# A change to a kernel

A Trainium2 kernel in raw Bass. Each change is traced through the code before it is run; then its result is given, and at the end why.

## The inputs

From the reference program:

~~~python
D_MODEL = 1024
BATCH = 1
SEQ = 256
DEPTH = 1
HEAD_DIM = 64
NSA_HEADS = D_MODEL // 128
NSA_KV_HEADS = 2
NSA_GROUP = NSA_HEADS // NSA_KV_HEADS
CMP_LEN = 32
CMP_STRIDE = 16
CMP_HIDDEN = 4 * HEAD_DIM
SLC_BLOCK = 64
SLC_TOPN = 16
WINDOW = 512
Q_BLOCK = 128
NSA_BRANCHES = 3
POOL_WINDOWS = (2, 4, 8, 16)
POOL_WIDTH = D_MODEL // 4
POOL_GROUP_DIM = POOL_WIDTH // 4
CONV_WIDTH = D_MODEL // 4
CONV_K = 3
N_BRANCHES = 3
NSA_Q_DIM = NSA_HEADS * HEAD_DIM
NSA_KV_DIM = 6 * NSA_KV_HEADS * HEAD_DIM
NSA_GATE_DIM = NSA_HEADS * NSA_BRANCHES
MERGE_GATE_DIM = N_BRANCHES * D_MODEL
IN_SIZES = (NSA_Q_DIM, NSA_KV_DIM, NSA_GATE_DIM, POOL_WIDTH, CONV_WIDTH, CONV_WIDTH, CONV_WIDTH, MERGE_GATE_DIM)
IN_DIM = NSA_Q_DIM + NSA_KV_DIM + NSA_GATE_DIM + POOL_WIDTH + 3 * CONV_WIDTH + MERGE_GATE_DIM
N_EXPERT_GROUPS = 4
EXPERTS_PER_GROUP = 8
N_EXPERTS = N_EXPERT_GROUPS * EXPERTS_PER_GROUP
EXPERT_TOP_K = 2
D_EXPERT = D_MODEL // 4
RMS_EPS = 1e-6
NEG_INF = -1e30
def setup_inputs(seed: int = 0) -> dict:
    key = jax.random.key(seed)
    ks = jax.random.split(key, 24)
    nrm = lambda k, shape, s: jax.random.normal(k, shape, jnp.float32) * s
    L, D = DEPTH, D_MODEL
    return {
        'x': nrm(ks[0], (BATCH, SEQ, D), 1.0),
        'norm1_g': 1.0 + nrm(ks[1], (L, D), 0.02),
        'w_in': nrm(ks[2], (L, D, IN_DIM), D ** -0.5),
        'cmp_pe': nrm(ks[3], (L, 2, CMP_LEN, HEAD_DIM), 0.1),
        'cmp_w1': nrm(ks[4], (L, 2, CMP_LEN * HEAD_DIM, CMP_HIDDEN), (CMP_LEN * HEAD_DIM) ** -0.5),
        'cmp_w2': nrm(ks[5], (L, 2, CMP_HIDDEN, HEAD_DIM), CMP_HIDDEN ** -0.5),
        'w_nsa_proj': nrm(ks[6], (L, NSA_Q_DIM, D), NSA_Q_DIM ** -0.5),
        'pool_w': nrm(ks[7], (L, len(POOL_WINDOWS), POOL_GROUP_DIM, POOL_GROUP_DIM), POOL_GROUP_DIM ** -0.5),
        'pool_scale': 1.0 + nrm(ks[8], (L, POOL_WIDTH), 0.02),
        'w_pool_proj': nrm(ks[9], (L, POOL_WIDTH, D), POOL_WIDTH ** -0.5),
        'conv_w': nrm(ks[10], (L, CONV_K, CONV_WIDTH), CONV_K ** -0.5),
        'w_conv_proj': nrm(ks[11], (L, CONV_WIDTH, D), CONV_WIDTH ** -0.5),
        'w_o': nrm(ks[12], (L, D, D), D ** -0.5),
        'norm2_g': 1.0 + nrm(ks[13], (L, D), 0.02),
        'router_group_w': nrm(ks[14], (L, D, N_EXPERT_GROUPS), D ** -0.5),
        'router_group_b': nrm(ks[15], (L, N_EXPERT_GROUPS), 0.01),
        'router_expert_w': nrm(ks[16], (L, D, N_EXPERTS), D ** -0.5),
        'router_expert_b': nrm(ks[17], (L, N_EXPERTS), 0.01),
        'expert_w1': nrm(ks[18], (L, N_EXPERTS, D, D_EXPERT), D ** -0.5),
        'expert_w3': nrm(ks[19], (L, N_EXPERTS, D, D_EXPERT), D ** -0.5),
        'expert_w2': nrm(ks[20], (L, N_EXPERTS, D_EXPERT, D), D_EXPERT ** -0.5),
        'final_norm_g': 1.0 + nrm(ks[21], (D,), 0.02),
    }
def setup_inputs(seed=0):
    import zlib
    import numpy as np
    out = dict(_drawn_inputs(seed))
    spreads = {}
    factors = {'pool_scale': 4.603,
     'router_group_b': 48.552,
     'router_expert_b': 28.335,
     'final_norm_g': 7.575,
     'cmp_pe': 5.253,
     'norm2_g': 3.387}
    for name, (base, spread) in spreads.items():
        noise = np.random.default_rng([zlib.crc32(name.encode()), seed]).standard_normal(out[name].shape)
        drawn = base * np.exp(spread * noise) if base else spread * noise
        out[name] = __import__('jax').numpy.asarray(drawn.astype(out[name].dtype))
    for name, factor in factors.items():
        out[name] = (out[name] * factor).astype(out[name].dtype)
    return out
~~~

## The kernel

This version passes the check below. Parts that the changes do not touch are left out, as marked.

~~~python
from contextlib import ExitStack
import concourse.bass as bass
from concourse import mybir
ALU = mybir.AluOpType
ACT = mybir.ActivationFunctionType
AX = mybir.AxisListType
F32 = mybir.dt.float32
F32R = mybir.dt.float32r
I32 = mybir.dt.int32
P = 128
D = 1024
T = 256
NT = T // P
KT = D // P
HD = 64
HEADS = 8
KVG = 2
REP = HEADS // KVG
CMP_LEN, CMP_STRIDE = 32, 16
NCMP = T // CMP_STRIDE - CMP_LEN // CMP_STRIDE + 1
POOL_WINDOWS = (2, 4, 8, 16)
PAD = 16
CONV_K = 3
GROUPS, PER_GROUP = 4, 8
NE = GROUPS * PER_GROUP
ROWS = 1 + GROUPS
RC = ROWS * PER_GROUP
HID = D // 4
HT = HID // P
QC = D // 4
NQT = D // QC
CAP = 32
EB = P // CAP
NB = NE // EB
EPS = 1e-6
NEG = -1e30
SLOT = 2048
SLOTS = 24
SINGLES = 6
GATES = HEADS * 3
GELU_C = 0.7978845608028654
(CH_Q, CH_KV, CH_VG, CH_CK, CH_UH, CH_CV, CH_BC, CH_MG) = range(8)
N_G, N_LOOP = 6, 4
CH_NSA = CH_MG + N_G
CH_WO = CH_NSA + 1
N_CHUNKS = CH_WO + 2
VGC = 2 * P + GATES
HALF = D // 2
PROJ = 2 * HALF
SPLITS = [n for n in range(N_CHUNKS) if n not in (CH_CK, CH_CV)]
SLOT_CMP = 0
SLOT_FREE = 4
SLOT_PROJ, SLOT_PROJHI, SLOT_MIX = 7, 8, 9
SET_A, SET_B = 10, 14
SLOT_XLO, SLOT_MERGED, SLOT_O, SLOT_XHI = 18, 19, 20, 21
SLOT_ATT, SLOT_Q = 22, 23
AT = [*range(SLOTS), *range(SLOTS)]
CHUNK_SET = {n: (SET_A, SET_B)[i % 2] for i, n in enumerate(SPLITS)}
NQ1 = KT
NQ2 = NQT
NQ = NQ1 + NQ2
ROUND = 4
NC = ROUND * NQ
ECHUNK = EB * 2 * HID
MAXPASS = T // CAP
HELD = {s: [c for c in range(NC) if AT[c] == s] for s in range(SLOTS)}
def turn(c):
    return HELD[AT[c]].index(c)
def earlier(c):
    return HELD[AT[c]][turn(c) - 1] - (NC if turn(c) == 0 else 0)
PR_G1 = 0
PR_PS = PR_G1 + KT
PR_CW = PR_PS + 2
PR_PE = PR_CW + 2 * CONV_K
PR_G2 = PR_PE + CMP_LEN
PR_N = PR_G2 + KT
K_ID = 0
K_TRI = K_ID + P
K_ONE = K_TRI + P
K_IOTA = K_ONE + P
K_SL = K_IOTA + CAP
K_RK = K_SL + HEADS
K_FOLD = K_RK + PER_GROUP
K_CAP = K_FOLD + 32
K_FOLD2 = K_CAP + MAXPASS
K_CB = K_FOLD2 + RC
K_DIST = K_CB + NT * HEADS * 16
K_CM = K_DIST + 3 * P
K_IC = K_CM + NT * 16
K_N = K_IC + 2 * T
TAKEN = 1024.0
GIVEN = 16
def build(nc, x, params, consts, front, projs, small, wgrp, vecs, routerw, routerb, experts, out):
    with ExitStack() as ctx:
        start = {}
        def sb(name, shape, dt=F32):
            start[name] = (nc.sbuf_base + 31) // 32 * 32
            return ctx.enter_context(nc.sbuf_tensor(name, shape, dt))
        def over(name, shape, base, at=0):
            return nc.alloc_sbuf_tensor_at(name, shape, F32, offset=start[base] + 4 * at)
        def sem(name):
            return ctx.enter_context(nc.semaphore(name))
        bank = [ctx.enter_context(nc.psum_tensor(f"bank{i}", [P, 512], F32)) for i in range(8)]
        h = sb("h", [P, NT, D])
        con = sb("con", [P, K_DIST])
        prm = sb("prm", [P, PR_N])
        ring = sb("ring", [P, SLOTS, SLOT])
        stat = sb("stat", [P, 64])
        part = {s: over(f"part{s}", [P, SLOT], "ring", s * SLOT) for s in range(SET_A, SET_B + 4)}
# ... lines 110 to 147 left out
        PL = PAD + T
# ... lines 149 to 201 left out
        cmask = conf[:, K_CM - K_DIST:K_CM - K_DIST + NT * 16].rearrange("p (t c) -> p t c", c=16)
        icnt = conf[:, K_IC - K_DIST:K_N - K_DIST].rearrange("p (a t) -> p a t", a=2)
        rk8 = con[:, K_RK:K_RK + PER_GROUP]
        fold = con[:, K_FOLD:K_FOLD + 32]
        fold2 = con[:, K_FOLD2:K_FOLD2 + RC]
        steps_of_cap = con[:, K_CAP:K_CAP + MAXPASS]
        x_in = [sem(f"x_in{t}") for t in range(NT)]
        ident_in = sem("ident_in")
        con_in = sem("con_in")
        prm_in = sem("prm_in")
        small_in = sem("small_in")
        vec_in = sem("vec_in")
        first_in = [sem(f"first_in{half}") for half in range(2)]
        chunk_in = {s: sem(f"chunk_in{s}") for s in (0, 1, 2, 3, *range(SET_A, SET_B + 4, 2))}
        proj_in = [sem(f"proj_in{i}") for i in range(2)]
        expert_in = [sem(f"expert_in{i}") for i in range(SLOTS // 2)]
        last_in = sem("last_in")
        single_in = sem("single_in")
        expert_used = sem("expert_used")
        passes_done = sem("passes_done")
        out_done = sem("out_done")
        dve_step = sem("dve_step")
        zeros_set = sem("zeros_set")
        ssq_done = sem("ssq_done")
        rstd_done = sem("rstd_done")
        pool_step = sem("pool_step")
        warm_done = sem("warm_done")
        hi_done = sem("hi_done")
        split_done = sem("split_done")
        scaled = sem("scaled")
        xhi_done = sem("xhi_done")
# ... lines 233 to 329 left out
        def rows(ap):
            return ap.rearrange("p (r e) -> p r e", e=PER_GROUP)
        def of_tile(ap):
            return ap.rearrange("p (t r) -> p t r", t=NT)
        def per_row(ap):
            return ap.unsqueeze(2).to_broadcast([P, NT * ROWS, PER_GROUP])
        def flat(ap):
            n = len(ap.shape) - 1
            names = ["a", "b", "c", "d"][:n]
            return ap.rearrange(f"p {' '.join(names)} -> p ({' '.join(names)})") if n > 1 else ap
        def slot(n, half):
            return (CH_CK, CH_CV).index(n) * 2 + half if n in (CH_CK, CH_CV) else CHUNK_SET[n] + 2 * half
        def raw(n, half):
            return ring[:, slot(n, half)]
        def low(n, half):
            return part[slot(n, half)]
        def high(n, half):
            return part[slot(n, half) + 1]
        def before(n):
            return [m for m in range(n) if slot(m, 0) == slot(n, 0)]
        def splits(n, half):
            return 4 * (half + 1) if n == CH_Q else 8 + 2 * (SPLITS.index(n) - 1) + half + 1
        def q_pair(half, pair):
            return [w[:, 512 * pair:512 * (pair + 1)] for w in (raw(CH_Q, half), high(CH_Q, half), low(CH_Q, half))]
        def floats(n):
            return KT // 2 * VGC if n == CH_VG else SLOT
        def proj(i):
            return ring[:, SLOT_PROJ, (i % 2) * PROJ:(i % 2 + 1) * PROJ]
        def landed(eng, n, half):
            eng.wait_ge(chunk_in[slot(n, half)], 16 * (len(before(n)) + 1))
        def have_high(act, n, half):
            landed(act, n, half)
            c = floats(n)
            nc.scalar.copy(high(n, half)[:, 0:c].bitcast(F32R), raw(n, half)[:, 0:c]).then_inc(hi_done, 1)
        def have_low(dve, n, half):
            c = floats(n)
            dve.wait_ge(hi_done, splits(n, half))
            nc.vector.tensor_tensor(low(n, half)[:, 0:c].bitcast(F32R), raw(n, half)[:, 0:c], high(n, half)[:, 0:c], ALU.subtract).then_inc(split_done, 1)
        def xT(k):
            return bank[(0, 1, 2, 3, 6, 7, 5, 5)[k]][:, (k == 7) * T:((k == 7) + 1) * T]
        def second_out(qt, rows):
            return bank[(0, 3)[qt % 2]][rows, 0:QC]
        def summed(t, qt):
            c = t * QC if qt > 1 else qt * QC
            return bank[4 + t if qt < 2 else 4 + qt][:, c:c + QC]
        block = ctx.enter_context(nc.Block())
        @block.sync
        def _(sp):
# ... lines 378 to 381 left out
                            CH_UH: ((u_full, 1), (h_full, 1)), CH_CV: ((hidp_full, 3), (hidp_full, 4)),
                            CH_BC: ((b_full, 1), (c_full, 1)),
                            CH_NSA: ((y_full, 2 * N_LOOP + NT), (y_full, 2 * N_G))}
            for i in range(N_G):
                last_product[CH_MG + i] = ((g_used, i + 1), (g_full, NT * (i + 1)))
            def front_chunk(n, half):
                if before(n):
                    sp.wait_ge(*last_product[before(n)[-1]][half])
                c = floats(n)
                sp.dma_start(raw(n, half)[:, 0:c], front[n, half, :, 0:c]).then_inc(chunk_in[slot(n, half)], 16)
            def projections(i):
                if i >= 2:
                    sp.wait_ge(y_full, NT * (i - 1))
                sp.dma_start(proj(i), projs[i]).then_inc(proj_in[i % 2], 16)
            def single(c):
                return experts[c // NQ, c % NQ // 2, :, c % 2 * ECHUNK:(c % 2 + 1) * ECHUNK]
            def slots_of(c):
                return ring[:, AT[c]:AT[c] + 2].rearrange("p s c -> p (s c)")
            def early(first, end):
                for c in range(first, end):
                    sp.dma_start(ring[:, c], single(c)).then_inc(expert_in[c // 2], 16)
            sp.dma_start(ident, consts[:, K_ID:K_ID + P]).then_inc(ident_in, 16)
            pieces = front.rearrange("n h p c -> n h (p c)")[CH_Q].rearrange("h (q p c) -> h q p c", q=2, p=P)
            for half in range(2):
                for q, sem_in in ((0, first_in[half]), (1, chunk_in[slot(CH_Q, half)])):
                    sp.dma_start(raw(CH_Q, half)[:, 1024 * q:1024 * (q + 1)], pieces[half, q]).then_inc(sem_in, 16)
            sp.dma_start(con[:, P:], consts[:, P:K_DIST]).then_inc(con_in, 16)
            sp.dma_start(conf[:], consts[:, K_DIST:]).then_inc(con_in, 16)
            front_chunk(CH_KV, 0)
            front_chunk(CH_KV, 1)
            front_chunk(CH_CK, 0)
            front_chunk(CH_CK, 1)
            front_chunk(CH_VG, 0)
            front_chunk(CH_VG, 1)
            front_chunk(CH_CV, 0)
            front_chunk(CH_CV, 1)
# ... lines 418 to 449 left out
            sp.wait_ge(pc_done, 1)
            early(SLOT_Q, SLOTS)
            front_chunk(CH_WO, 0)
            front_chunk(CH_WO, 1)
            sp.wait_ge(oT_done, 2)
            early(SLOT_O, SLOT_XHI)
            front_chunk(CH_WO + 1, 0)
            front_chunk(CH_WO + 1, 1)
            sp.wait_ge(y_full, 2 * N_G)
            early(SLOT_ATT, SLOT_Q)
            sp.wait_ge(wo_used, 1)
            early(SET_A, SET_A + 2)
            sp.wait_ge(tr_full, 2 * NT)
            early(SLOT_MERGED, SLOT_O)
            sp.wait_ge(wo_used, 2)
            early(SET_A + 2, SET_B)
            sp.wait_ge(wo_used, 3)
            early(SET_B, SET_B + 2)
            sp.wait_ge(wo_full, 4)
            early(SET_B + 2, SLOT_MERGED)
            early(SLOT_XHI, SLOT_ATT)
            for c in range(SLOTS, SLOTS + SINGLES):
                sp.wait_ge(expert_used, GIVEN + earlier(c) + 1)
                sp.dma_start(ring[:, AT[c]], single(c)).then_inc(expert_in[AT[c] // 2] if c % 2 else single_in, 16)
            for c in range(SLOTS + SINGLES, NC - 2, 2):
                sp.wait_ge(expert_used, GIVEN + earlier(c + 1) + 1)
                sp.dma_start(slots_of(c), experts[c // NQ, c % NQ // 2]).then_inc(expert_in[AT[c] // 2], 16)
            for c, sem_in in ((NC - 2, expert_in[AT[NC - 2] // 2]), (NC - 1, last_in)):
                sp.wait_ge(expert_used, GIVEN + earlier(c) + 1)
                sp.dma_start(ring[:, AT[c]], single(c)).then_inc(sem_in, 16)
            sp.wait_ge(passes_done, 1)
            passes = sp.value_load(npass[0:1, 0:1], min_val=1, max_val=MAXPASS)
            rounds = experts.rearrange("(r b) q p c -> r b q p c", b=ROUND)
            with sp.Fori(1, passes * (NB // ROUND)) as r:
                for c in range(0, NC - 2, 2):
                    sp.wait_ge(expert_used, r * NC + (GIVEN + earlier(c + 1) + 1))
                    sp.dma_start(slots_of(c), rounds[bass.ds(r % (NB // ROUND), 1), c // NQ, c % NQ // 2]
                                 .rearrange("o p c -> (o p) c")).then_inc(expert_in[AT[c] // 2], 16)
                for c, sem_in in ((NC - 2, expert_in[AT[NC - 2] // 2]), (NC - 1, last_in)):
                    sp.wait_ge(expert_used, r * NC + (GIVEN + earlier(c) + 1))
                    sp.dma_start(ring[:, AT[c]], rounds[bass.ds(r % (NB // ROUND), 1), c // NQ, c % NQ // 2, :, c % 2 * ECHUNK:(c % 2 + 1) * ECHUNK]
                                 .rearrange("o p c -> (o p) c")).then_inc(sem_in, 16)
            sp.wait_ge(expert_used, passes * (NC * NB // ROUND) + (GIVEN - NQ + 2))
            sp.dma_start(fing[:], vecs.to_broadcast([P, D])).then_inc(vec_in, 16)
            for half, t in ((0, 0), (0, 1), (1, 0)):
                c = slice(half * HALF, (half + 1) * HALF)
                sp.wait_ge((dve_fin, act_fin)[t], half + 1)
                sp.dma_start(out[t * P:(t + 1) * P, c], fin[:, t, c]).then_inc(out_done, 16)
            sp.wait_ge(out_done, 16 * 2 * NT)
        @block.gpsimd
        def _(pool):
            nc.gpsimd.memset(upad[:, :, 0:PAD], 0.0).then_inc(zeros_set, 1)
            nc.gpsimd.memset(s2[:, :, 0:PAD], 0.0).then_inc(zeros_set, 1)
            nc.gpsimd.memset(s4[:, :, 0:PAD], 0.0).then_inc(zeros_set, 1)
            nc.gpsimd.memset(zpad[:, :, 0:2], 0.0).then_inc(zeros_set, 1)
            nc.gpsimd.memset(hidT[:], 0.0).then_inc(zeros_set, 1)
# ... lines 506 to 511 left out
            def step(ins):
                steps[0] += 1
                ins.then_inc(pool_step, 1)
                pool.wait_ge(pool_step, steps[0])
            def rstd(col, done):
                nc.gpsimd.tensor_tensor(stat[:, col + 2:col + 4], stat[:, col:col + 2], stat[:, 32:34], ALU.pow).then_inc(done, 1)
            def half_means(first, col, before, done):
                pool.wait_ge(ssq_done, before + NT)
                step(nc.gpsimd.tensor_scalar(stat[:, col:col + 2], stat[:, first:first + 2], EPS, None, ALU.add))
                pool.wait_ge(ssq_done, before + 2 * NT)
                step(nc.gpsimd.tensor_tensor(stat[:, col:col + 2], stat[:, col:col + 2], stat[:, first + 2:first + 4], ALU.add))
                rstd(col, done)
# ... lines 524 to 550 left out
        def _(act):
# ... lines 552 to 561 left out
            def q_high(half, pair):
                if pair < 2:
                    act.wait_ge(first_in[half], 16)
                else:
                    landed(act, CH_Q, half)
                r, hi, lo = q_pair(half, pair)
                nc.scalar.copy(hi.bitcast(F32R), r).then_inc(hi_done, 1)
            def x_high(k):
                act.wait_ge(xT_full, k + 1 if k < 6 else KT)
                nc.scalar.activation(xhi[:, k].bitcast(F32R), xT(k), ACT.Copy,
                                     scale=prm[:, PR_G1 + k:PR_G1 + k + 1]).then_inc(xhi_done, 1)
# ... lines 573 to 616 left out
            def projection_high(i):
                act.wait_ge(proj_in[i % 2], 16 * (i // 2 + 1))
                if i >= 2:
                    act.wait_ge(y_full, NT * (i - 1))
                nc.scalar.copy(projhi[:, i % 2].bitcast(F32R), proj(i)).then_inc(projhi_done, 1)
            projection_high(0)
            def exps(n):
                u = n % 4
                act.wait_ge(s_max, n + 1)
                if n >= 2:
                    act.wait_ge(pT_full, n - 1)
                nc.scalar.activation(sP[:, u % 2, 0:P], sS[:, u % 2, 0:P], ACT.Exp,
                                     bias=smx[:, u % 2, 0:1], accum_out=ssum[:, u, 0:1])
                nc.scalar.activation(sP[:, u % 2, P:3 * P], sS[:, u % 2, P:3 * P], ACT.Exp,
                                     bias=smx[:, u % 2, 1:2], accum_out=ssum[:, u, 1:2]).then_inc(p_done, 1)
            def take_pT(n):
                act.wait_ge(pT_full, n + 1)
                if n >= 2:
                    act.wait_ge(pv_full, n // 2)
                nc.scalar.copy(sPT[n % 2], bank[6][:, 0:3 * P]).then_inc(pT_done, 1)
            def gate_tanh(n, t):
                act.wait_ge(g_full, NT * n + t + 1)
                if n == N_G - 1:
                    act.wait_ge(pv_full, 2 * N_LOOP)
                elif n > 0:
                    act.wait_ge(merge_done, NT * (n - 1) + t + 1)
                else:
                    act.wait_ge(conv_done, 1)
                dst = gates[t + (NT if n == N_G - 1 else 0)]
                nc.scalar.activation(dst, bank[t][:], ACT.Tanh, scale=0.5).then_inc(g_done, 1)
            for i in range(N_LOOP):
# ... lines 648 to 684 left out
            def merged_high(a, t):
                act.wait_ge(tr_full, NT * a + t + 1)
                nc.scalar.copy(mhi[:, 4 * a:4 * a + 4, t * P:(t + 1) * P].bitcast(F32R),
                               bank[(6, 4)[a] + t][:].rearrange("p (k q) -> p k q", q=P)).then_inc(mhi_done, 1)
# ... lines 689 to 695 left out
            def square(n):
                t, half = n % 2, n // 2
                act.wait_ge(h_done, n + 1)
                nc.scalar.activation(bank[n][:], h[:, t, half * 512:(half + 1) * 512], ACT.Square,
                                     scale=D ** -0.5, accum_out=stat[:, 4 + n:5 + n]).then_inc(ssq_done, 1)
            def h2T_part(n):
                act.wait_ge(h2T_full, n + 1)
                nc.scalar.copy(h2T[n], bank[4 + n][:]).then_inc(h2T_done[n // 2], 1)
# ... lines 704 to 715 left out
            def gathered_copy(b):
                act.wait_ge(xg_full, b * 2 + 2)
                for k in range(4):
                    ins = nc.scalar.activation(xgT[:, k], bank[2][:, k * P:(k + 1) * P], ACT.Copy, scale=prm[:, PR_G2 + k:PR_G2 + k + 1])
                ins.then_inc(xg0_done, 1)
            def hidden(after):
                act.wait_ge(hid1_full, after)
                act.wait_ge(cmb_done, after)
                nc.scalar.activation(sl1, bank[0][:, 0:HID], ACT.Silu, scale=rslot).then_inc(silu_done, 1)
                act.wait_ge(hT_full, after)
                nc.scalar.copy(flat(hT), bank[1][:, 0:HT * P]).then_inc(hT_done, 1)
            def second_copy(after, qt):
                act.wait_ge(ye_full, after * NQT + (qt + 1))
                nc.scalar.copy(yN[:, qt * QC:(qt + 1) * QC], second_out(qt, slice(0, P))).then_inc(yn_done, 1)
# ... lines 730 to 741 left out
            def last_square(n, t):
                qt, b = ((1, bank[4 + t][:]), (2, bank[6][:, t * QC:(t + 1) * QC]), (3, bank[7][:, t * QC:(t + 1) * QC]))[n]
                act.wait_ge(comb_done, passes * (NQT * NB) + (qt + 1))
                nc.scalar.activation(last_squares[:, t, (0, 512, 768)[n]:(512, 768, D)[n]], b, ACT.Square,
                                     scale=D ** -0.5, accum_out=stat[:, 12 + NT * n + t:13 + NT * n + t]).then_inc(ssq_done, 1)
# ... lines 747 to 765 left out
        def _(dve):
# ... lines 767 to 769 left out
            def step(ins):
                counted[0] += 1
                ins.then_inc(dve_step, 1)
                dve.wait_ge(dve_step, counted[0])
            def scale_x(t, half):
                dve.wait_ge(rstd_done, t + 1)
                c = slice(half * HALF, (half + 1) * HALF)
                nc.vector.tensor_scalar(xs[:, t, c], h[:, t, c], stat[:, 22 + t:23 + t], None, ALU.mult).then_inc(scaled, 1)
            def q_low(half, pair):
                dve.wait_ge(hi_done, 4 * half + pair + 1)
                r, hi, lo = q_pair(half, pair)
                nc.vector.tensor_tensor(lo.bitcast(F32R), r, hi, ALU.subtract).then_inc(split_done, 1)
            def x_low(k):
                dve.wait_ge(xhi_done, k + 1 if k < 6 else KT)
                nc.vector.scalar_tensor_tensor(xlo[:, k].bitcast(F32R), xT(k), prm[:, PR_G1 + k:PR_G1 + k + 1], xhi[:, k],
                                               ALU.mult, ALU.subtract).then_inc(xnT_done, 1)
# ... lines 786 to 848 left out
            def projection_low(i):
                dve.wait_ge(projhi_done, i + 1)
                nc.vector.tensor_tensor(projlo[:, i % 2].bitcast(F32R), proj(i), projhi[:, i % 2], ALU.subtract).then_inc(proj_split, 1)
            def scores(n):
                i, u = n // 4, n % 4
                g = u % 2
                dve.wait_ge(s_full, n + 1)
                if n >= 2:
                    dve.wait_ge(p_done, n - 1)
                step(nc.vector.scalar_tensor_tensor(sS[:, u % 2], dist, con[:, K_SL + i + g * REP:K_SL + i + g * REP + 1],
                                                    bank[4 + u % 2][:, 0:3 * P], ALU.mult, ALU.add))
                nc.vector.tensor_reduce(smx[:, u % 2, 0:1], sS[:, u % 2, 0:P], AX.X, ALU.max, negate=True)
                nc.vector.tensor_reduce(smx[:, u % 2, 1:2], sS[:, u % 2, P:3 * P], AX.X, ALU.max,
                                        negate=True).then_inc(s_max, 1)
            def weigh(n):
                i, u = n // 4, n % 4
                g, b = u % 2, u // 2
                dve.wait_ge(p_done, n + 1)
                step(nc.vector.reciprocal(coef[:, u], ssum[:, u]))
                gv = gts[:].rearrange("p t (a c) -> p a c t", c=3)[:, i + g * REP, 1 + b]
                step(nc.vector.tensor_tensor(coef[:, u], coef[:, u], gv, ALU.mult))
                nc.vector.tensor_scalar(sP[:, u % 2, 0:P], sP[:, u % 2, 0:P], coef[:, u, 0:1], None, ALU.mult)
                nc.vector.tensor_scalar(sP[:, u % 2, P:3 * P], sP[:, u % 2, P:3 * P], coef[:, u, 1:2], None,
                                        ALU.mult).then_inc(weighed, 1)
            def merge(n, t):
                dve.wait_ge(g_done, NT * n + t + 1)
                dve.wait_ge(y_full, NT * n + t + 1)
                cols = slice(HALF, D) if n in (2, 3, 5) else slice(0, HALF)
                m = merged[:, t, cols]
                gate = gates[t + (NT if n == N_G - 1 else 0)]
                y = bank[(4 if n == N_G - 1 else 2) + t][:]
                if n in (0, 2):
                    nc.vector.scalar_tensor_tensor(m, gate, 1.0, y, ALU.add, ALU.mult).then_inc(merge_done, 1)
                else:
                    step(nc.vector.scalar_tensor_tensor(gate, gate, 1.0, y, ALU.add, ALU.mult))
                    nc.vector.tensor_tensor(m, m, gate, ALU.add).then_inc(merge_done, 1)
            def take_o(i):
                dve.wait_ge(pv_full, 2 * i + 2)
                nc.vector.tensor_copy(oT[:, i], bank[7][:, 0:T]).then_inc(o_read, 1)
# ... lines 888 to 901 left out
            def mixed_pool():
                dve.wait_ge(mix_full, 1)
                for a in range(2):
                    ins = nc.vector.tensor_scalar(poolT[:, a], bank[6][:, a * T:(a + 1) * T],
                                                  prm[:, PR_PS + a:PR_PS + a + 1], 0.5, ALU.mult, ALU.mult)
                ins.then_inc(poolT_done, 1)
            def hidden_read():
                dve.wait_ge(hid_full, 1)
                nc.vector.tensor_copy(hidg[:], bank[7][:, 0:4 * 32].rearrange("p (a c) -> p a c", c=32)[:, :, 0:2 * NCMP]).then_inc(hid_done, 1)
            def gelu_argument():
                dve.wait_ge(hid_done, 1)
                step(nc.vector.tensor_tensor(hidu[:], hidg[:], hidg[:], ALU.mult))
                step(nc.vector.tensor_scalar(hidu[:], hidu[:], 0.044715, 1.0, ALU.mult, ALU.add))
                nc.vector.tensor_tensor(hidu[:], hidu[:], hidg[:], ALU.mult).then_inc(gelu_in, 1)
            def gelu_product():
                dve.wait_ge(tanh_done, 1)
                for g in range(KVG):
                    c = slice(g * NCMP, (g + 1) * NCMP)
                    ins = nc.vector.scalar_tensor_tensor(hidT[:, :, g, 0:NCMP], hidu[:, :, c], 1.0, hidg[:, :, c], ALU.add, ALU.mult)
                ins.then_inc(hidT_done, 1)
# ... lines 922 to 989 left out
            def merged_low(a, t):
                dve.wait_ge(mhi_done, NT * a + t + 1)
                nc.vector.tensor_tensor(mlo[:, 4 * a:4 * a + 4, t * P:(t + 1) * P].bitcast(F32R),
                                        bank[(6, 4)[a] + t][:].rearrange("p (k q) -> p k q", q=P),
                                        mhi[:, 4 * a:4 * a + 4, t * P:(t + 1) * P], ALU.subtract).then_inc(mlo_done, 1)
# ... lines 995 to 1021 left out
            def first_largest(top, gap, key, big, of, vals, inc):
                step(nc.vector.tensor_reduce(top, rows(vals), AX.X, ALU.max))
                ins = nc.vector.tensor_tensor(rows(gap), rows(vals), per_row(top), ALU.subtract)
                if inc:
                    ins.then_inc(sub_done, 1)
                    dve.wait_ge(sub_done, 1)
                else:
                    step(ins)
                step(nc.vector.scalar_tensor_tensor(rows(key), rows(gap), 0.0, rk, ALU.is_equal, ALU.mult))
                step(nc.vector.tensor_reduce(big, rows(key), AX.X, ALU.max))
                step(nc.vector.tensor_tensor(rows(of), rows(key), per_row(big), ALU.is_equal))
# ... lines 1033 to 1049 left out
            def count_passes():
                dve.wait_ge(count_full, 1)
                step(nc.vector.tensor_reduce(pcnt[:, 0:1], bank[0][:, 0:NE], AX.X, ALU.max))
                step(nc.vector.tensor_scalar(pcnt[:, 8:8 + MAXPASS], steps_of_cap, pcnt[:, 0:1], None, ALU.is_lt))
                step(nc.vector.tensor_reduce(pcnt[:, 1:2], pcnt[:, 8:8 + MAXPASS], AX.X, ALU.add))
                step(nc.vector.tensor_scalar(pcnt[:, 2:3], pcnt[:, 1:2], float(NB // ROUND), -1.0, ALU.mult, ALU.add))
                nc.vector.tensor_copy(npass[:], pcnt[:, 1:3]).then_inc(passes_done, 1)
            def select_tokens(of, bb):
                nc.vector.tensor_tensor(sel, iota.unsqueeze(1).unsqueeze(1).to_broadcast([P, NT, EB, CAP]),
                                        of[:, :, bass.ds(bb * EB, EB)].unsqueeze(3).to_broadcast([P, NT, EB, CAP]),
                                        ALU.is_equal).then_inc(sel_step, 1)
            def select_weights(b, bb):
                dve.wait_ge(sel_step, b + 1)
                dve.wait_ge(comb_ready, 1)
                nc.vector.tensor_tensor(selw, sel, comb[:, :, bass.ds(bb * EB, EB)].unsqueeze(3).to_broadcast([P, NT, EB, CAP]),
                                        ALU.mult).then_inc(sel_done, 1)
            def select(b, bb):
                select_tokens(rank, bb)
                select_weights(b, bb)
            def gathered(b):
                dve.wait_ge(xg_full, b * 2 + 2 + 1)
                nc.vector.tensor_tensor(xgT[:, 4:8], bank[2][:].rearrange("p (k s) -> p k s", k=4),
                                        prm[:, PR_G2 + 4:PR_G2 + 8].unsqueeze(2).to_broadcast([P, 4, P]), ALU.mult).then_inc(xg1_done, 1)
                dve.wait_ge(cmb_full, b + 1)
                nc.vector.tensor_copy(rslot, bank[1][:, T:T + 1])
                nc.vector.tensor_copy(cmbT, bank[1][:, 0:T]).then_inc(cmb_done, 1)
            def through(b):
                dve.wait_ge(silu_done, b + 1)
                nc.vector.scalar_tensor_tensor(hN, bank[0][:, HID:2 * HID], rslot, sl1, ALU.mult, ALU.mult).then_inc(hn_done, 1)
# ... lines 1079 to 1100 left out
            def gain(qt, c, sums, squares_done):
                dve.wait_ge(comb_done, passes * (NQT * NB) + (qt + 1))
                dve.wait_ge(ssq_done, squares_done)
                nc.vector.tensor_tensor(fin[:, 1, c], sums, fing[:, c], ALU.mult).then_inc(gained, 1)
# ... lines 1105 to 1118 left out
        def _(pe):
# ... lines 1120 to 1123 left out
            def keep_busy(n, stationary, moving):
                for _ in range(n):
                    mm(bank[7][:, 0:2 * P], stationary, moving, start=True, stop=True)
# ... lines 1127 to 1136 left out
            def product(dst, whi, wlo, ahi, alo, start, stop):
                mm(dst, whi, ahi, start=start, stop=False)
                mm(dst, whi, alo, start=False, stop=False)
                return mm(dst, wlo, ahi, start=False, stop=stop)
            def parts(n, half, c):
                return [w[:, 0:floats(n)].bitcast(F32R).rearrange("p (k c) -> p k c", c=c) for w in (high(n, half), low(n, half))]
            def split(n, half):
                pe.wait_ge(split_done, splits(n, half))
            XH, XL = xhi[:].bitcast(F32R), xlo[:].bitcast(F32R)
            def channels(dst, w, c0, ks=range(KT), last=KT - 1, ahi=XH, alo=XL):
                for k in ks:
                    ins = product(dst, w[0][:, k, c0:c0 + P], w[1][:, k, c0:c0 + P], ahi[:, k], alo[:, k], k == 0, k == last)
                return ins
            def pair(dst, n, half, full):
                split(n, half)
                for a in range(2):
                    ins = channels(dst[:, a * T:(a + 1) * T], parts(n, half, 2 * P), a * P)
                ins.then_inc(full, 1)
# ... lines 1155 to 1177 left out
            def compress(a):
                for half in range(2):
                    landed(pe, (CH_CK, CH_CV)[a], half)
                    w = raw((CH_CK, CH_CV)[a], half).rearrange("p (j c) -> p j c", j=8)
                    for j in range(8):
                        r = slice(32 * (j % 4), 32 * (j % 4) + 32)
                        ins = mm(bank[6 + a][r, 0:2 * P], fpe[:, a, 8 * half + j], w[:, j],
                                 start=(half == 0 and j < 4), stop=(half == 1 and j >= 4))
                    ins.then_inc(hidp_full, 1)
# ... lines 1187 to 1211 left out
            def s_unit(n):
                i, u = n // 4, n % 4
                g, b = u % 2, u // 2
                rows = slice(g * HD, (g + 1) * HD)
                if n >= 2:
                    pe.wait_ge(s_max, n - 1)
                for t in range(NT):
                    ins = mm(bank[4 + u % 2][:, t * P:(t + 1) * P + t * P], qT[rows, i, t * P:(t + 1) * P],
                             kT[rows, b, 0:(t + 1) * P], start=True, stop=True)
                ins.then_inc(s_full, 1)
            def t_unit(n):
                pe.wait_ge(weighed, n + 1)
                if n >= 1:
                    pe.wait_ge(pT_done, n)
                else:
                    pe.wait_ge(poolT_done, 1)
                for c in range(3):
                    ins = nc.tensor.transpose(bank[6][:, c * P:(c + 1) * P], sP[:, n % 2, c * P:(c + 1) * P], ident)
                ins.then_inc(pT_full, 1)
            def pv_units(i, b):
                pe.wait_ge(pT_done, 4 * i + 2 * b + 2)
                if b == 0 and i > 0:
                    pe.wait_ge(o_read, i)
                elif b == 0:
                    pe.wait_ge(hid_done, 1)
                for kt in range(NT):
                    for g in range(KVG):
                        d = slice(g * HD, (g + 1) * HD)
                        q, p = (slice(0, T), slice(0, T)) if kt == 0 else (slice(P, T), slice(2 * P, 3 * P))
                        ins = mm(bank[7][d, q], vN[:, b, kt, d], sPT[g][:, p], start=(b == 0 and kt == 0), stop=(b == 1 and kt == 1))
                ins.then_inc(pv_full, 1)
            def gate(n, half, t):
                split(CH_MG + n, half)
                if half == 0 and n > 0:
                    pe.wait_ge(g_done, NT * (n - 1) + t + 1)
                whi, wlo = parts(CH_MG + n, half, HALF)
# ... lines 1248 to 1253 left out
                if half == 1:
                    ins.then_inc(g_full, 1)
                elif t == NT - 1:
                    ins.then_inc(g_used, 1)
            def mixed_part(n, t):
# ... lines 1259 to 1333 left out
            def nsa(a, t):
# ... lines 1335 to 1340 left out
                OH, OL = ohi.bitcast(F32R), olo.bitcast(F32R)
# ... lines 1342 to 1346 left out
            def merged_turned(a):
                for t in range(NT):
                    pe.wait_ge(merge_done, NT * (N_LOOP + a) + t + 1)
                    for k in range(4):
                        c = (4 * a + k) * P
                        ins = nc.tensor.transpose(bank[(6, 4)[a] + t][:, k * P:(k + 1) * P], merged[:, t, c:c + P], ident)
                    ins.then_inc(tr_full, 1)
            def output(n, k):
                t, half = n % 2, n // 2
                whi, wlo = parts(CH_WO + k // 4, k // 2 % 2, D)
                cols, wc = slice(t * P, (t + 1) * P), slice(half * 512, (half + 1) * 512)
                MH, ML = mhi[:, k].bitcast(F32R), mlo[:, k].bitcast(F32R)
                mm(bank[n][:], MH[:, cols], whi[:, k % 2, wc], start=(k == 0), stop=False)
                mm(bank[n][:], MH[:, cols], wlo[:, k % 2, wc], start=False, stop=False)
                return mm(bank[n][:], ML[:, cols], whi[:, k % 2, wc], start=False, stop=(k == KT - 1))
# ... lines 1362 to 1399 left out
            for qt in (2, 3):
                for t in range(NT):
                    mm(summed(t, qt), ident, h[:, t, qt * QC:(qt + 1) * QC], start=(t == 0), stop=False)
            pe.wait_ge(mask_done, 1)
            mm(bank[1][:, 0:NT * NE], tri, flat(mask), start=True, stop=False)
            mm(bank[1][:, NE:2 * NE], ones, mask[:, 0], start=False, stop=True).then_inc(rank_full, 1)
            for t in range(NT):
                ins = mm(bank[0][:, 0:NE], ones, mask[:, t], start=(t == 0), stop=(t == NT - 1))
            ins.then_inc(count_full, 1)
            def expert(j, q, e):
                return ring[:, AT[j * NQ + q], e * 512:(e + 1) * 512]
            def second_weights(j, qt, ht, e):
                return ring[:, AT[j * NQ + NQ1 + qt], (ht * EB + e) * QC:(ht * EB + e + 1) * QC]
            def have_expert(bb, j, q):
                c = j * NQ + q
                if SLOTS <= c < SLOTS + SINGLES and c % 2 == 0:
                    pe.wait_ge(single_in, 16 * (SINGLES // 2))
                if c == NC - 1:
                    pe.wait_ge(last_in, bb * 16 + 16)
                else:
                    pe.wait_ge(expert_in[AT[c] // 2], bb * (16 * len(HELD[AT[c]])) + 16 * (turn(c) + 2))
            def gather(*ks):
                for k in ks:
                    for t in range(NT):
                        ins = mm(bank[2][:, (k % 4) * P:(k % 4 + 1) * P], h[:, t, k * P:(k + 1) * P],
                                 flat(sel[:, t]), start=(t == 0), stop=(t == NT - 1))
                    if k % 4 == 3:
                        ins.then_inc(xg_full, 1)
            pe.wait_ge(sel_step, 1)
            for k in range(4):
                for t in range(NT):
                    ins = mm(bank[2 + k // 2][:, (k % 2) * P:(k % 2 + 1) * P], h[:, t, k * P:(k + 1) * P],
                             flat(sel[:, t]), start=(t == 0), stop=(t == NT - 1))
                if k % 2:
                    ins.then_inc(xg_full, 1)
            pe.wait_ge(passes_done, 1)
            passes = pe.value_load(npass[0:1, 0:1], min_val=1, max_val=MAXPASS)
            def round_of_blocks(bb, last):
                for j in range(ROUND):
                    b = bb * ROUND + j
                    pe.wait_ge(hn_done, b + 1)
                    for q in range(NQ1):
# ... lines 1442 to 1447 left out
                        if q == 4:
                            pe.wait_ge(xg1_done, b + 2)
                        have_expert(bb, j, q)
                        for e in range(EB):
                            ins = mm(bank[0][CAP * e:CAP * (e + 1)], xgT[:, q, CAP * e:CAP * (e + 1)],
                                     expert(j, q, e), start=(q == 0), stop=(q == NQ1 - 1))
                        if q == NQ1 - 1:
                            ins.then_inc(hid1_full, 1)
                        else:
                            ins.then_inc(expert_used, 1)
                        if q == 2:
                            pe.wait_ge(sel_done, b + 1)
# ... lines 1460 to 1464 left out
                            ins.then_inc(cmb_full, 1)
                        if j == ROUND - 1 and q >= 4:
                            pe.wait_ge(sel_step, b + 2)
                            gather(q - 4)
                    if j < ROUND - 1:
                        pe.wait_ge(sel_step, b + 2)
                        gather(0, 1)
                    pe.wait_ge(hn_done, b + 2)
                    pe.wait_ge(cmb_done, b + 1)
                    pe.sem_inc(expert_used, 1)
                    for k in range(HT):
                        ins = nc.tensor.transpose(bank[1][:, k * P:(k + 1) * P], hN[:, k * P:(k + 1) * P], ident)
                    ins.then_inc(hT_full, 1)
                    if j < ROUND - 1:
                        gather(2)
                    pe.wait_ge(hT_done, b + 2)
                    def second(qt):
                        have_expert(bb, j, NQ1 + qt)
                        for ht in range(HT):
                            for e in range(EB):
                                ins = mm(second_out(qt, slice(CAP * e, CAP * (e + 1))), hT[:, ht, CAP * e:CAP * (e + 1)],
                                         second_weights(j, qt, ht, e), start=(ht == 0), stop=(ht == HT - 1))
                        ins.then_inc(ye_full, 1)
                    def combine(qt):
                        pe.wait_ge(yn_done, b * NQT + (qt + 1) + 1)
                        pe.sem_inc(expert_used, 1)
                        for t in range(NT):
                            ins = mm(summed(t, qt), cmbT[:, t * P:(t + 1) * P], yN[:, qt * QC:(qt + 1) * QC],
                                     start=False, stop=last and j == ROUND - 1 and (qt == 1 or qt > 1 and t == NT - 1))
                        ins.then_inc(comb_done, 1)
                    second(0)
                    if j < ROUND - 1:
                        gather(3)
                    second(1)
                    combine(0)
                    if j < ROUND - 1:
                        second(2)
                        combine(1)
                    else:
                        combine(1)
                        second(2)
                        combine(2)
                    second(3)
                    if j < ROUND - 1:
                        combine(2)
                    combine(3)
            with pe.Fori(0, passes * (NB // ROUND) - 1) as bb:
                round_of_blocks(bb, False)
            round_of_blocks(pe.value_load(npass[0:1, 1:2], min_val=1, max_val=MAXPASS * (NB // ROUND) - 1), True)
def constants():
    import numpy as np
# ... lines 1516 to 1544 left out
def kernel(**inputs):
# ... lines 1546 to 1549 left out
    def tiles(w):
        return w.reshape(-1, P, w.shape[1]).transpose(1, 0, 2).reshape(P, -1)
    w_in = a["w_in"][0]
    o_kv, o_gate = HEADS * HD, HEADS * HD + 6 * KVG * HD
    o_u = o_gate + GATES
    o_m = o_u + 4 * 256
    wq = w_in[:, 0:o_kv].reshape(D, KVG, REP, HD).transpose(0, 2, 1, 3).reshape(D, HEADS * HD)
    front = np.zeros((N_CHUNKS, 2, P, SLOT), np.float32)
    def put(n, w, by_columns=True):
        for half, part in enumerate(np.split(w, 2, axis=1 if by_columns else 0)):
            part = tiles(part)
            front[n, half, :, 0:part.shape[1]] = part
    def gate(i, c0, n):
        return w_in[:, o_m + i * D + c0:o_m + i * D + c0 + n]
    k_cmp, v_cmp, k_slc, v_slc, k_win, v_win = (w_in[:, o_kv + P * i:o_kv + P * (i + 1)] for i in range(6))
    put(CH_Q, wq)
    front[CH_Q] = front[CH_Q].reshape(2, P, 2, SLOT // 2).transpose(0, 2, 1, 3).reshape(2, P, SLOT)
    put(CH_KV, np.concatenate([k_cmp, v_cmp, k_slc, k_win], axis=1))
    put(CH_VG, np.concatenate([v_slc, v_win, w_in[:, o_gate:o_u]], axis=1), False)
# ... lines 1569 to 1574 left out
    projs = np.stack([tiles(a[("w_pool_proj", "w_conv_proj")[i % 2]][0][:, HALF * (i // 2):HALF * (i // 2 + 1)])
                      for i in range(N_LOOP)])
    put(CH_NSA, a["w_nsa_proj"][0].reshape(KVG, REP, HD, D).transpose(1, 0, 2, 3).reshape(HEADS * HD, D))
    for i in range(2):
        put(CH_WO + i, a["w_o"][0][512 * i:512 * i + 512], False)
    params = np.concatenate([
        a["norm1_g"][0].reshape(KT, P), a["pool_scale"][0].reshape(2, P), a["conv_w"][0].reshape(2 * CONV_K, P),
        a["cmp_pe"][0].reshape(CMP_LEN, P), a["norm2_g"][0].reshape(KT, P)]).T
    wgrp = np.zeros((P, 2, P), np.float32)
    for g in range(4):
        o = (g % 2) * HD
        wgrp[o:o + HD, g // 2, o:o + HD] = a["pool_w"][0, g]
    w1 = a["expert_w1"][0].reshape(NB, EB, NQ1, P, HID)
    w3 = a["expert_w3"][0].reshape(NB, EB, NQ1, P, HID)
    w2 = a["expert_w2"][0].reshape(NB, EB, HT, P, NQT, QC)
    experts = np.concatenate([
        np.concatenate([w1, w3], axis=4).transpose(0, 2, 3, 1, 4).reshape(NB, NQ1, P, ECHUNK),
        w2.transpose(0, 4, 3, 2, 1, 5).reshape(NB, NQ2, P, ECHUNK)], axis=1)
    experts = experts.reshape(NB, NQ // 2, 2, P, ECHUNK).transpose(0, 1, 3, 2, 4).reshape(NB, NQ // 2, P, 2 * ECHUNK)
    arrays = {
        "x": a["x"][0],
        "params": params,
        "consts": constants(),
        "front": front,
        "projs": projs,
        "small": tiles(a["cmp_w2"][0].reshape(2 * HID, HD)),
        "wgrp": wgrp.reshape(P, 2 * P),
        "vecs": a["final_norm_g"][None],
        "routerw": tiles(np.concatenate([np.pad(a["router_group_w"][0], ((0, 0), (0, PER_GROUP - GROUPS))), a["router_expert_w"][0],
                                            np.zeros((D, HD - RC), np.float32)], axis=1)),
        "routerb": np.concatenate([a["router_group_b"][0], np.full(PER_GROUP - GROUPS, NEG, np.float32), a["router_expert_b"][0]])[None],
        "experts": experts,
    }
    nc = bacc.Bacc("TRN2", target_bir_lowering=False, num_devices=1, dynamic_dma_scratch_size=256)
    args, feed = [], {}
    for name, v in arrays.items():
        feed[f"in_{name}"] = np.ascontiguousarray(v)
        args.append(nc.dram_tensor(f"in_{name}", v.shape, F32, kind="ExternalInput").ap())
    args.append(nc.dram_tensor("out_y", (T, D), F32, kind="ExternalOutput").ap())
    build(nc, *args)
    r = run(nc, [feed], core_ids=[0])
    return r.results[0]["out_y"].reshape(1, T, D)
~~~

## The check

Each version is built for the chip and then run in the instruction-level simulator with its race detector on. The run must end, and the outputs must be finite and agree with the reference within bounds. A version can fail by a data race, a semaphore race, a deadlock, NaN or inf, wrong values, a read of memory that it has not written, or a refusal by the build. The simulator fills memory that was never written with NaN and refuses most reads of bytes that still belong to an earlier tile.

## Change 1, to the kernel above

~~~diff
--- before.py
+++ after.py
@@ -36,7 +36,8 @@
 NEG = -1e30
 SLOT = 2048
 SLOTS = 24
-SINGLES = 6
+SINGLES = 8
+QUAD = 4
 GATES = HEADS * 3
 GELU_C = 0.7978845608028654
 (CH_Q, CH_KV, CH_VG, CH_CK, CH_UH, CH_CV, CH_BC, CH_MG) = range(8)
@@ -214,7 +215,7 @@
         first_in = [sem(f"first_in{half}") for half in range(2)]
         chunk_in = {s: sem(f"chunk_in{s}") for s in (0, 1, 2, 3, *range(SET_A, SET_B + 4, 2))}
         proj_in = [sem(f"proj_in{i}") for i in range(2)]
-        expert_in = [sem(f"expert_in{i}") for i in range(SLOTS // 2)]
+        expert_in = [sem(f"expert_in{i}") for i in range(SLOTS // QUAD)]
         last_in = sem("last_in")
         single_in = sem("single_in")
         expert_used = sem("expert_used")
@@ -394,12 +395,12 @@
                     sp.wait_ge(y_full, NT * (i - 1))
                 sp.dma_start(proj(i), projs[i]).then_inc(proj_in[i % 2], 16)
             def single(c):
-                return experts[c // NQ, c % NQ // 2, :, c % 2 * ECHUNK:(c % 2 + 1) * ECHUNK]
-            def slots_of(c):
-                return ring[:, AT[c]:AT[c] + 2].rearrange("p s c -> p (s c)")
+                return experts[c // NQ, c % NQ // QUAD, :, c % QUAD * ECHUNK:(c % QUAD + 1) * ECHUNK]
+            def slots_of(c, n):
+                return ring[:, AT[c]:AT[c] + n].rearrange("p s c -> p (s c)")
             def early(first, end):
                 for c in range(first, end):
-                    sp.dma_start(ring[:, c], single(c)).then_inc(expert_in[c // 2], 16)
+                    sp.dma_start(ring[:, c], single(c)).then_inc(expert_in[c // QUAD], 16)
             sp.dma_start(ident, consts[:, K_ID:K_ID + P]).then_inc(ident_in, 16)
             pieces = front.rearrange("n h p c -> n h (p c)")[CH_Q].rearrange("h (q p c) -> h q p c", q=2, p=P)
             for half in range(2):
@@ -468,26 +469,29 @@
             sp.wait_ge(wo_full, 4)
             early(SET_B + 2, SLOT_MERGED)
             early(SLOT_XHI, SLOT_ATT)
+            LAST = ((NC - 4, 2, expert_in[-1]), (NC - 2, 1, expert_in[-1]), (NC - 1, 1, last_in))
             for c in range(SLOTS, SLOTS + SINGLES):
                 sp.wait_ge(expert_used, GIVEN + earlier(c) + 1)
-                sp.dma_start(ring[:, AT[c]], single(c)).then_inc(expert_in[AT[c] // 2] if c % 2 else single_in, 16)
-            for c in range(SLOTS + SINGLES, NC - 2, 2):
-                sp.wait_ge(expert_used, GIVEN + earlier(c + 1) + 1)
-                sp.dma_start(slots_of(c), experts[c // NQ, c % NQ // 2]).then_inc(expert_in[AT[c] // 2], 16)
-            for c, sem_in in ((NC - 2, expert_in[AT[NC - 2] // 2]), (NC - 1, last_in)):
-                sp.wait_ge(expert_used, GIVEN + earlier(c) + 1)
-                sp.dma_start(ring[:, AT[c]], single(c)).then_inc(sem_in, 16)
+                sp.dma_start(ring[:, AT[c]], single(c)).then_inc(expert_in[AT[c] // QUAD] if c % QUAD == QUAD - 1 else single_in, 16)
+            for c in range(SLOTS + SINGLES, NC - QUAD, QUAD):
+                sp.wait_ge(expert_used, GIVEN + earlier(c + QUAD - 1) + 1)
+                sp.dma_start(slots_of(c, QUAD), experts[c // NQ, c % NQ // QUAD]).then_inc(expert_in[AT[c] // QUAD], 16)
+            for c, n, sem_in in LAST:
+                o = c % QUAD * ECHUNK
+                sp.wait_ge(expert_used, GIVEN + earlier(c + n - 1) + 1)
+                sp.dma_start(slots_of(c, n), experts[c // NQ, c % NQ // QUAD, :, o:o + n * ECHUNK]).then_inc(sem_in, 16)
             sp.wait_ge(passes_done, 1)
             passes = sp.value_load(npass[0:1, 0:1], min_val=1, max_val=MAXPASS)
             rounds = experts.rearrange("(r b) q p c -> r b q p c", b=ROUND)
             with sp.Fori(1, passes * (NB // ROUND)) as r:
-                for c in range(0, NC - 2, 2):
-                    sp.wait_ge(expert_used, r * NC + (GIVEN + earlier(c + 1) + 1))
-                    sp.dma_start(slots_of(c), rounds[bass.ds(r % (NB // ROUND), 1), c // NQ, c % NQ // 2]
-                                 .rearrange("o p c -> (o p) c")).then_inc(expert_in[AT[c] // 2], 16)
-                for c, sem_in in ((NC - 2, expert_in[AT[NC - 2] // 2]), (NC - 1, last_in)):
-                    sp.wait_ge(expert_used, r * NC + (GIVEN + earlier(c) + 1))
-                    sp.dma_start(ring[:, AT[c]], rounds[bass.ds(r % (NB // ROUND), 1), c // NQ, c % NQ // 2, :, c % 2 * ECHUNK:(c % 2 + 1) * ECHUNK]
+                for c in range(0, NC - QUAD, QUAD):
+                    sp.wait_ge(expert_used, r * NC + (GIVEN + earlier(c + QUAD - 1) + 1))
+                    sp.dma_start(slots_of(c, QUAD), rounds[bass.ds(r % (NB // ROUND), 1), c // NQ, c % NQ // QUAD]
+                                 .rearrange("o p c -> (o p) c")).then_inc(expert_in[AT[c] // QUAD], 16)
+                for c, n, sem_in in LAST:
+                    o = c % QUAD * ECHUNK
+                    sp.wait_ge(expert_used, r * NC + (GIVEN + earlier(c + n - 1) + 1))
+                    sp.dma_start(slots_of(c, n), rounds[bass.ds(r % (NB // ROUND), 1), c // NQ, c % NQ // QUAD, :, o:o + n * ECHUNK]
                                  .rearrange("o p c -> (o p) c")).then_inc(sem_in, 16)
             sp.wait_ge(expert_used, passes * (NC * NB // ROUND) + (GIVEN - NQ + 2))
             sp.dma_start(fing[:], vecs.to_broadcast([P, D])).then_inc(vec_in, 16)
@@ -1412,12 +1416,14 @@
                 return ring[:, AT[j * NQ + NQ1 + qt], (ht * EB + e) * QC:(ht * EB + e + 1) * QC]
             def have_expert(bb, j, q):
                 c = j * NQ + q
-                if SLOTS <= c < SLOTS + SINGLES and c % 2 == 0:
-                    pe.wait_ge(single_in, 16 * (SINGLES // 2))
+                if SLOTS <= c < SLOTS + SINGLES and c % QUAD == 0:
+                    pe.wait_ge(single_in, 16 * (QUAD - 1) * ((c - SLOTS) // QUAD + 1))
                 if c == NC - 1:
                     pe.wait_ge(last_in, bb * 16 + 16)
                 else:
-                    pe.wait_ge(expert_in[AT[c] // 2], bb * (16 * len(HELD[AT[c]])) + 16 * (turn(c) + 2))
+                    g = AT[c] // QUAD
+                    loads = 3 if g == SLOTS // QUAD - 1 else 2
+                    pe.wait_ge(expert_in[g], bb * (16 * loads) + 16 * (QUAD - 1 + turn(c) + 1 + (c == NC - 2)))
             def gather(*ks):
                 for k in ks:
                     for t in range(NT):
@@ -1590,7 +1596,7 @@
     experts = np.concatenate([
         np.concatenate([w1, w3], axis=4).transpose(0, 2, 3, 1, 4).reshape(NB, NQ1, P, ECHUNK),
         w2.transpose(0, 4, 3, 2, 1, 5).reshape(NB, NQ2, P, ECHUNK)], axis=1)
-    experts = experts.reshape(NB, NQ // 2, 2, P, ECHUNK).transpose(0, 1, 3, 2, 4).reshape(NB, NQ // 2, P, 2 * ECHUNK)
+    experts = experts.reshape(NB, NQ // QUAD, QUAD, P, ECHUNK).transpose(0, 1, 3, 2, 4).reshape(NB, NQ // QUAD, P, QUAD * ECHUNK)
     arrays = {
         "x": a["x"][0],
         "params": params,
~~~

### Trace

1. Hunks, in order.
- `SINGLES` goes from 6 to 8, and `QUAD = 4` is new.
- `expert_in` shrinks from 12 semaphores to `SLOTS // QUAD` = 6.
- `single`, and `early` through it, index `experts` by quads, and `slots_of(c, n)` now takes n slots of `ring`; `early` increments `expert_in[c // QUAD]`.
- SP round 0 and its loop: singles c = 24..31 onto `single_in` or `expert_in`, quad loads, the new `LAST` triple, and `expert_used` thresholds.
- PE `have_expert`: new thresholds on `single_in` and `expert_in[g]`.
- Host: `experts` is reshaped to [NB, NQ//4, P, 4·ECHUNK].

2. Shapes. NQ = 8 + 4 = 12, NC = 48, EB = 4, NB = 8, ECHUNK = 4·2·256 = 2048 = SLOT. `experts` is [8, 3, 128, 8192]. Chunk q of a block sits in quad q//4 at columns (q%4)·2048. `single(c)` uses `c % NQ // QUAD` and `c % QUAD`; 12 is a multiple of 4, so c%4 = q%4. A quad load writes `ring[:, AT[c]:AT[c]+4]`, 8192 floats per partition, with AT[c] = c mod 24, at most slots 20..23. `LAST`: c = 44 has o = 0, n = 2, slots 20–21; c = 46 has o = 4096, slot 22; c = 47 has o = 6144, slot 23. All are fp32 copies with 128 partitions into SBUF from SP, in bounds. No SBUF growth.

3. Increments of `expert_in` in round 0. HELD[s] = [s, s+24]; turn(c) is 0 for c < 24 and 1 above.
- The `early` calls give each group four DMAs: 64. The calls for slots 0..17 are partly in lines left out; the printed ones cover 10..23, and group 5 receives 20, 21, 22, 23.
- Singles: c = 27 raises group 0 to 80, c = 31 raises group 1 to 80. c = 24, 25, 26, 28, 29, 30 go to `single_in`, six DMAs, total 96.
- `range(32, 44, 4)`: c = 32, 36, 40 raise groups 2, 3, 4 to 80.
- `LAST`: c = 44 raises group 5 to 80, c = 46 to 96; c = 47 gives `last_in` 16.

4. PE thresholds on `expert_in`, bb = 0: 16·(3 + turn + 1 + (c == 46)). Turn 0 waits for 64, turn 1 for 80, c = 46 for 96. Can a turn-1 DMA fill the 64? The first turn-1 DMA on group 0 is c = 27, behind `expert_used >= GIVEN + 3 + 1`; that count follows PE's use of chunk 3, after its wait for 64. For group 5, c = 44 waits on `earlier(45)` = 21, count GIVEN + 22, after PE's wait at c = 20. The 64 is therefore met by the four early loads alone.

5. Loop rounds. Each of `range(0, 44, 4)` adds 16: groups 0–4 get two per round (c and c+24), group 5 gets c = 20, then 44 and 46, three. This agrees with `loads`. Group 0 with bb = 1: waits 32 + 64 = 96 (after 80, quad c = 0) and 112 (quad c = 24). Group 5 with bb = 1: 48 + 64 = 112, then 128, then 144; round 0 ended at 96, so the counts line up. With bb = 2: 160 after 144. `last_in` rises by 16 per round against `bb*16 + 16`. Quad c = 24 in round r waits for chunk 3 of that round to be used, which follows PE's wait for quad c = 0, so those two are never in flight together.

6. Slot reuse. Quad c = 0 in round 1 waits for 48 + 16 + earlier(3) + 1 = 48 + 16 − 21 + 1 = 44 = GIVEN + 28, the count after chunk 27, the last earlier holder of slots 0..3. Quad c = 32 in round 0 waits for GIVEN + 12, the use of chunk 11, covering slots 8..11. The highest slot of each quad is used last, so one threshold covers four slots.

7. Deadlock? The quad for chunks c..c+3 needs chunk c − 21 used, while PE needs it only at c. The delayed increments (`pe.sem_inc(expert_used, 1)` in `combine` and after `hn_done`) lag by at most two chunks: `second(2)` precedes `combine(1)`. Twenty-one chunks of slack exceed that, and `single_in` for c = 24 needs only chunk 2 used. No cycle among the printed lines; part of `round_of_blocks` is left out.

8. `single_in`. PE waits at c = 24 for 16·3·1 = 48 and at c = 28 for 16·3·2 = 96. The DMAs on it are c = 24, 25, 26, 28, 29, 30, issued behind `expert_used >= GIVEN + earlier(c) + 1` with earlier(c) = c − 24, so counts GIVEN + 1, 2, 3, 5, 6, 7. Is DMA 28 held until the first three have landed, or until PE's wait at 24 has passed? Its only gate is the use of chunk 4, and SP waits on no completion count of `single_in`. PE reaches c = 24 at j = 2, q = 0, long after chunks 4..6 of j = 0. So all six DMAs can be issued before the wait for 48, with nothing ordering them. The Trainium skill, page "DMA: Bandwidth & Descriptors", states that HWDGE completion is not FIFO per issuing engine, and that with two DMAs in flight on one semaphore the later one's engine completions can fill the count meant for the earlier. The value 48 can be made of increments from 28, 29 or 30 while 24, 25 or 26 is incomplete. The earlier code waited for `16 * (SINGLES // 2)` = 48, the full total of its three DMAs (24, 26, 28); the new wait at c = 24 asks for half of 96. This is a wait that different increments can meet. Chunks 25 and 26 have no wait on it of their own: theirs is `expert_in[0] >= 80`, which counts DMA 27. The wait on `single_in` thus does not establish the arrival of the bytes that the matmuls read in slots 0..2 at j = 2.

9. The wait at c = 28 for 96 is the full total and sound. In later rounds `single_in` stays at 96, and the quads at c = 24, 28 are covered by `expert_in` as in step 5.

10. Group 5, second turn. PE waits at c = 44 for 80, meant for DMA 44. DMA 46 increments the same semaphore and is gated by `earlier(46)` = 22, count GIVEN + 23, reached at j = 1, well before PE's wait at c = 44 (j = 3, q = 8). Both DMAs can be in flight, and 80 can be met by DMA 46 in whole or part. In the earlier code c = 44 used `expert_in[10]` and c = 46 used `expert_in[11]`, apart. The same fault recurs each round (128 with bb = 1).

11. Weighing. Layout, totals, slot reuse and liveness close. Two partial waits on shared DMA semaphores do not: `single_in >= 48` at c = 24 and `expert_in[5] >= 80` at c = 44. Both are missing orders in every schedule, in round 0, which always runs. The first in PE's program order is `single_in`; the read of slot 0 comes after that wait. The forecast is a semaphore race.

Verdict before the run: it fails with a semaphore race (chance of passing: 6 in 100).

### Result

The version failed with a semaphore race.

~~~text
SemaphoreRace: PE (I-3204) waits for semaphore $126 single_in >= 48, which can be met by SP (I-190) (incremented it to 16), SP (I-192) (incremented it to 32), SP (I-194) (incremented it to 48) and also by SP (I-198) (incremented it to 64), SP (I-200) (incremented it to 80), SP (I-202) (incremented it to 96): on hardware the wait may pass after either.
~~~

## Trying a fix

Step 8 found it: I-190, I-192, I-194 are chunks 24–26, I-198, I-200, I-202 chunks 28–30, likely by order. PE (I-3204) must ask `single_in` for 96. Step 10's twin remains: chunk 46 needs its own semaphore.

~~~diff
--- before.py
+++ after.py
@@ -217,5 +217,5 @@
         proj_in = [sem(f"proj_in{i}") for i in range(2)]
         expert_in = [sem(f"expert_in{i}") for i in range(SLOTS // QUAD)]
-        last_in = sem("last_in")
+        last_in = [sem(f"last_in{i}") for i in range(2)]
         single_in = sem("single_in")
         expert_used = sem("expert_used")
@@ -470,5 +470,5 @@
             early(SET_B + 2, SLOT_MERGED)
             early(SLOT_XHI, SLOT_ATT)
-            LAST = ((NC - 4, 2, expert_in[-1]), (NC - 2, 1, expert_in[-1]), (NC - 1, 1, last_in))
+            LAST = ((NC - 4, 2, expert_in[-1]), (NC - 2, 1, last_in[0]), (NC - 1, 1, last_in[1]))
             for c in range(SLOTS, SLOTS + SINGLES):
                 sp.wait_ge(expert_used, GIVEN + earlier(c) + 1)
@@ -1418,11 +1418,10 @@
                 c = j * NQ + q
                 if SLOTS <= c < SLOTS + SINGLES and c % QUAD == 0:
-                    pe.wait_ge(single_in, 16 * (QUAD - 1) * ((c - SLOTS) // QUAD + 1))
-                if c == NC - 1:
-                    pe.wait_ge(last_in, bb * 16 + 16)
+                    pe.wait_ge(single_in, 16 * (QUAD - 1) * (SINGLES // QUAD))
+                if c >= NC - 2:
+                    pe.wait_ge(last_in[c - (NC - 2)], bb * 16 + 16)
                 else:
                     g = AT[c] // QUAD
-                    loads = 3 if g == SLOTS // QUAD - 1 else 2
-                    pe.wait_ge(expert_in[g], bb * (16 * loads) + 16 * (QUAD - 1 + turn(c) + 1 + (c == NC - 2)))
+                    pe.wait_ge(expert_in[g], bb * 32 + 16 * (QUAD + turn(c)))
             def gather(*ks):
                 for k in ks:
~~~

The wait for 96 takes all six increments of `single_in`; the last DMA on it needs only chunk 6 used, so no cycle arises. Every group of `expert_in` now ends round 0 at 80 and gains 32 per round; bb = 1 asks for 96 and 112. Chunks 46 and 47 each gain 16 per round on their own semaphore. One semaphore is added, still fewer than before the change. What remains is a fault in left-out lines, chiefly the early calls. Chance of passing: 88 in 100.

The patched version passed the check.

The patched version passed; it was not run on a chip. The patch cures both shared waits, though the split for chunk 46 had no run of its own. "PE (I-3204) must ask `single_in` for 96" is too strong: one semaphore per quad, each with 48, would also order it. Waiting for 96 gives up starting chunk 24 before loads 28 to 30 land. That the early calls match the counts is a guess at left-out lines.

## Why change 1 failed

The rule is the one that step 8 takes from the Trainium skill, page "DMA: Bandwidth & Descriptors": HWDGE completion is not FIFO per issuing engine, and a later DMA on a shared semaphore can fill the count meant for an earlier one. Before the change, `16 * (SINGLES // 2)` was the full total of the three loads on `single_in`, and chunks 44 and 46 counted on two different semaphores.

A chip is exposed too, at the wait of step 10, `expert_in[5] >= 80` at c = 44: the page reports stale partitions seen on trn2 in this pattern. Matmuls could read old weights in slots 20 and 21 (not run).

The trace in hindsight. Step 8 decided it and holds. The second fault, in step 10, is not in the message. The patched version removes it by giving load 46 `last_in[0]` and counting `bb * 32`; its failure alone was not run, so the ranking in step 11 is confirmed only for the first fault. Step 3 rested on left-out `early` calls for slots 0 to 9, and steps 4, 6 and 7 on left-out increments behind `GIVEN` and part of `round_of_blocks`. The patched version keeps those SP thresholds, which supports them in the simulator only.

To carry over. When DMA loads are regrouped onto fewer semaphores, list every DMA that increments each one, and check that each wait asks for the full total of all loads that can be issued before the wait passes. A partial count is sound only where the later loads are gated by something that follows that wait, or that follows the landing of the loads it counts.
